# A change to a kernel

A Trainium2 kernel in raw Bass. Each change is traced through the code before it is run; then its result is given, and at the end why.

## The inputs

From the reference program:

~~~python
D_MODEL = 2048
BATCH = 1
SEQ = 256
DEPTH = 1
N_DIFF_HEADS = 8
DIFF_QK_DIM = 64
DIFF_V_DIM = 2 * DIFF_QK_DIM
N_DSA_HEADS = 8
DSA_HEAD_DIM = 128
N_IDX_HEADS = 16
IDX_DIM = 64
INDEX_TOPK = 256
D_FF = ((8 * D_MODEL // 3 + 255) // 256) * 256
ROPE_THETA = 500000.0
ROPE_FRACTION = 4
Q_BLOCK = 128
ADA_CHUNKS = 6
RMS_EPS = 1e-6
DIFF_Q = N_DIFF_HEADS * 2 * DIFF_QK_DIM
DIFF_K = N_DIFF_HEADS * 2 * DIFF_QK_DIM
DIFF_V = N_DIFF_HEADS * DIFF_V_DIM
DSA_Q = N_DSA_HEADS * DSA_HEAD_DIM
DSA_K = DSA_HEAD_DIM
DSA_V = DSA_HEAD_DIM
IDX_Q = N_IDX_HEADS * IDX_DIM
IDX_K = IDX_DIM
IDX_W = N_IDX_HEADS
PROJ_SIZES = (DIFF_Q, DIFF_K, DIFF_V, DSA_Q, DSA_K, DSA_V, IDX_Q, IDX_K, IDX_W)
PROJ_TOTAL = sum(PROJ_SIZES)
MIX_WIDTH = DIFF_V + N_DSA_HEADS * DSA_HEAD_DIM
GRID_W = 64
N_META = 16
EPS = 1e-6
NEG_INF = -1e30
NA_HEADS = 8
NA_HEAD_DIM = 128
NA_WIN_ROWS = 8
NA_WIN_COLS = 16
NA_COL_BLOCK = 16
NA_KEY_COLS = NA_COL_BLOCK + NA_WIN_COLS
MLA_HEADS = 8
MLA_Q_RANK = 512
def setup_inputs(seed=0):
    out = dict(first_inputs(seed))
    for name, value in second_inputs(seed + 1).items():
        if name != "x":
            out[name + "_2"] = value
    return out
def setup_inputs(seed=0):
    import zlib
    import numpy as np
    out = dict(_drawn_inputs(seed))
    spreads = {}
    factors = {'g_ffn_post': 3.429,
     'lambda_q1': 8.0,
     'na_q_g_2': 3.783,
     'na_k_g_2': 3.006,
     'na_meta_bias_2': 11.905,
     'mla_cq_g_2': 4.405,
     'mla_q_g_2': 4.319,
     'mla_k_g_2': 4.763,
     'conv_b_2': 30.433,
     'na_rpb_2': 5.655,
     'na_out_g_2': 2.758,
     'mla_out_g_2': 2.79,
     'ffn_norm_g_2': 4.083}
    for name, (base, spread) in spreads.items():
        noise = np.random.default_rng([zlib.crc32(name.encode()), seed]).standard_normal(out[name].shape)
        drawn = base * np.exp(spread * noise) if base else spread * noise
        out[name] = __import__('jax').numpy.asarray(drawn.astype(out[name].dtype))
    for name, factor in factors.items():
        out[name] = (out[name] * factor).astype(out[name].dtype)
    return out
~~~

## The kernel

This version passes the check below. Parts that the changes do not touch are left out, as marked.

~~~python
from contextlib import ExitStack
import math
import numpy as np
import concourse.bass as bass
from concourse import mybir
from concourse.alu_op_type import AluOpType as ALU
F32 = mybir.dt.float32
F32R = mybir.dt.float32r
I32 = mybir.dt.int32
ACT = mybir.ActivationFunctionType
AX = mybir.AxisListType.X
P = 128
D = 2048
KT = D // P
S = 256
META = 16
N2 = S + META
# ... lines 18 to 28 left out
NA_SCALE = 128 ** -0.5
# ... lines 30 to 39 left out
C_ID, C_RA, C_RB, C_RX, C_RM, C_COL, C_J = 0, 128, 256, 384, 640, 704, 768
# ... lines 41 to 79 left out
    first = np.clip(q - 8, 0, 48)
# ... lines 81 to 98 left out
BLOCKS_NA = BLOCKS_UP + 4
# ... lines 100 to 103 left out
FREED_NA = BLOCKS_NA - 11
# ... lines 105 to 148 left out
        for ins in links:
# ... lines 150 to 152 left out
def program(nc, a):
    with ExitStack() as ctx:
# ... lines 155 to 173 left out
        x_hi = place("x_hi", [P, KT, N2], F32R)
# ... lines 175 to 196 left out
        rstd_rows = place("rstd_rows", [16, N2])
# ... lines 198 to 203 left out
        mbias8 = place("mbias8", [8, META + 1])
# ... lines 205 to 253 left out
        bank = [ctx.enter_context(nc.psum_tensor(f"bank{i}", [P, COLS], F32)) for i in range(8)]
        ident = cst[:, C_ID:C_ID + P]
# ... lines 256 to 262 left out
        tile_done = sem("tile_done")
        bank_freed = sem("bank_freed")
# ... lines 265 to 281 left out
        n_sq, n_col, n_rstd, n_bc, n_app, n_hi, n_lo = (sem("norm_" + s) for s in (
            "squared", "summed", "rstd", "spread", "applied", "high", "low"))
        r_sin, r_cos, r_sum, r_out = sem("rope_sin"), sem("rope_cos"), sem("rope_summed"), sem("rope_copied")
        v_turned, v_copied = sem("v_turned"), sem("v_copied")
# ... lines 286 to 291 left out
        m_query, m_scored, m_masked, m_exp, m_normed, m_turned, m_copied, m_out, m_taken = (
# ... lines 293 to 296 left out
        lat_high, lat_low = sem("latent_high"), sem("latent_low")
# ... lines 298 to 310 left out
        norms, at = {}, dict(sq=0, col=0, presum=0, norm=0, group=0, use=0, split=0)
        def norm(name, n, dim, groups, uses, split=False, presum=None, given=None, shared=None, direct=0,
                 column=False):
            norms[name] = dict(n=n, dim=dim, groups=groups, uses=uses, split=split, presum=presum, given=given,
                               shared=shared, direct=direct, column=column or presum is not None or given is not None,
                               first=dict(at))
            tiles = 0 if given is not None else sum(len(g) for g in groups) + (shared is not None)
# ... lines 318 to 321 left out
            at["group"] += len(groups) if uses else 0
            at["use"] += len(uses)
            at["split"] += len(uses) if split else 0
        def g_col(v, rows=P):
            return vec[0:rows, v:v + 1]
        def one(rows=P):
# ... lines 328 to 335 left out
        norm("attn_pre", S, D, [[x_res[:, t, 0:S] for t in range(KT)]],
             [(0, x_res[:, t, 0:S], gain[:, 0, t:t + 1], x_hi[:, t, 0:S], x_lo[:, t, 0:S],
               mod[:, SH_A + t:SH_A + t + 1]) for t in range(KT)], True, given=x_sum)
        norm("diff", S, P, [[dout[:, h, :]] for h in range(8)],
             [(h, dout[:, h, :], lamv[:, 7:8], x_hi[:, h, 0:S], x_lo[:, h, 0:S], None) for h in range(8)], True)
# ... lines 341 to 343 left out
        norm("ffn_pre", S, D, [[x_res[:, t, 0:S] for t in range(KT)]],
             [(0, x_res[:, t, 0:S], gain[:, 0, t:t + 1], x_hi[:, t, 0:S], x_lo[:, t, 0:S],
# ... lines 346 to 349 left out
        norm("mix", N2, D, [[x_res[:, t, :] for t in range(KT)]],
             [(0, x_res[:, t, :], g_col(V_MIX + t), x_hi[:, t, :], x_lo[:, t, :], None) for t in range(KT)], True,
             column=True)
        for part, first_tile in (("na_q0", 0), ("na_q1", 4), ("na_k0", 8), ("na_k1", 12)):
# ... lines 354 to 356 left out
        latents = [proj2[:, T2_CQ + t, :] for t in range(6)]
        norm("latent", N2, 512, [latents[0:4], latents[4:6] * 2],
             [(t // 4, latents[t], g_col(V_CQG + t if t < 4 else V_CKVG + t - 4), latents[t]) for t in range(6)])
        norm("na_out", NC, 1024, [[na_out[:, t, :] for t in range(8)]],
             [(0, na_out[:, t, :], g_col(V_NAOUT + t), x_hi[:, t, 0:NC], x_lo[:, t, 0:NC], None)
# ... lines 362 to 365 left out
        norm("mla_out", NC, 1024, [[mla_out[:, t, :] for t in range(8)]],
             [(0, mla_out[:, t, :], g_col(V_MLAOUT + t), x_hi[:, 8 + t, 0:NC], x_lo[:, 8 + t, 0:NC], None)
              for t in range(8)], True, mla_out_ssq, direct=1)
        norm("ffn2", NC, D, [[x_res[:, t, 0:NC] for t in range(KT)]],
             [(0, x_res[:, t, 0:NC], g_col(V_FFN + t), x_hi[:, t, 0:NC], x_lo[:, t, 0:NC], None)
# ... lines 371 to 377 left out
        def square_ring(name):
            return sq if name == "diff" else sq_wide if norms[name]["n"] == N2 and name != "mix" else sq4
        def column_bank(b):
            return bank[(7, 6, 4)[b]]
        def sum_bank(name):
            return bank[5 if name == "diff" else 7]
        def spread_row(name, g, rows, n):
            if name == "diff":
# ... lines 386 to 392 stand in the diff
                                       "split": len(n["uses"]), "col": 1 if n["presum"] is not None else
                                       sum(len(g) for g in n["groups"]) + (n["shared"] is not None)}[what]
        def pair(k):
            return rope1[:, k, :].unsqueeze(1).broadcast_to([P, 2, S])
# ... lines 397 to 528 left out
        def _(pool):
# ... lines 530 to 545 left out
            def presum_blocks(name, buf, freed):
                n = norms[name]["n"]
                with pool.Fori(0, 3) as i:
                    added_up.enter(i, 4)
                    chain.n.enter(i, 4)
                    for m in range(4):
                        pool.wait_ge(bank_freed, 4 + 4 * freed + i * 4 + m + 1)
# ... lines 553 to 587 left out
            def rotate_cos(which, after):
                steps, first = TURNS[which]
                after()
                for j, (src, _, cos, _, _, _) in enumerate(steps):
                    r = first + j
                    if r >= 2:
                        pool.wait_ge(r_out, r - 1)
                    pool.tensor_tensor(rope_at(rope_buf(which, 1, src), r, src), src, cos,
                                       ALU.mult).then_inc(r_cos, 1)
            def add_branch(name, branch, first):
                for t in range(KT):
                    if t in DVE_ADDS:
                        continue
                    pool.wait_ge(n_app, norms[name]["first"]["use"] + t + 1)
                    pool.tensor_tensor(x_res[:, t, 0:S], x_res[:, t, 0:S], branch[:, t, :],
                                       ALU.add).then_inc(added, 1)
            for r, (src, sin, cos, _, _, _) in enumerate(turns1):
                pool.wait_ge(rows_in[r], 16 * (2, 8, 8, 8, 4)[r])
                if r >= 2:
                    pool.wait_ge(r_sum, r - 1)
                    pool.wait_ge(r_out, r - 1)
# ... lines 609 to 638 left out
            for k in range(6):
                pool.wait_ge(lat_high, k + 1)
                pool.tensor_tensor(x_lo[:, 8 + k, :], latents[k], x_hi[:, 8 + k, :], ALU.subtract).then_inc(lat_low, 1)
            def presum_heads(name, out, g0, meta):
                presum_start(name)
                pool.wait_ge(m_taken, meta)
                for h in range(7):
                    pool.wait_ge(h_taken, g0 + h + 1)
# ... lines 647 to 653 left out
            rotate_cos("query", lambda: pool.wait_ge(bank_freed, 4 + 4 * (FREED_IN2 + 4)))
            pool.wait_ge(tile_done, 4 + 4 * BLOCKS_UP)
            pool.wait_ge(n_col, norm_end("na_out", "col"))
# ... lines 657 to 666 left out
        def _(act):
            d, su, t, ad, ur = Count(), Count(), Count(4), Count(), Count()
            def split(width=UK * COLS, skip=0, used=0, tiles=None):
# ... lines 670 to 676 left out
                act.activation(w_hi[ps][:, 0:width], raw[slot][:, 0:width], ACT.Copy).then_inc(hi_ready, 1)
# ... lines 678 to 688 left out
            def take(m, fn, inc=1):
                act.wait_ge(tile_done, t.value(m + 1))
                fn(bank[m]).then_inc(bank_freed, inc)
# ... lines 692 to 724 left out
            for g in range(KT // 2):
                act.wait_ge(x_turned, g + 1)
                act.activation(x_res[:, 2 * g:2 * g + 2, 0:S], bank[g % 2][:, :].rearrange(
                    "p (t n) -> p t n", t=2), ACT.Copy).then_inc(x_copied, 1)
            def take_row(s):
# ... lines 730 to 734 left out
                act.activation(ada_acc[:, :], bank[7][:, :], ACT.Copy).then_inc(ada_rows, 1)
            def take_columns(s):
                act.wait_ge(ada_cols, s + 1)
                act.activation(mod[:, 4 * ADA_ORDER[s]:4 * ADA_ORDER[s] + 4], bank[7][:, 0:4],
                               ACT.Copy).then_inc(ada_copied, 1)
            def take_ada(sums=bank[4][:, 0:4]):
                act.wait_ge(ada_cols, ad.value(1))
                act.activation(mod[:, bass.ds(ad.value() * 4, 4)], sums, ACT.Copy).then_inc(ada_copied, 1)
# ... lines 743 to 749 left out
            act.dma_start(mbias[:, :, 1:META + 1], src.unsqueeze(0).broadcast_to([P, 8, META])).then_inc(mb_in, 16)
            act.dma_start(mbias8[:, 1:META + 1], src).then_inc(mb_in, 16)
# ... lines 752 to 777 left out
            def highs(name, k0=0, k1=KT):
                n = norms[name]
                for k, (_, _, _, hi, _, shift) in list(enumerate(n["uses"]))[k0:k1]:
                    act.wait_ge(n_app, n["first"]["use"] + k + 1)
# ... lines 782 to 791 left out
            def scatter(r, rows, tiles, src, one=None):
                act.wait_ge(r_out, r + 1)
# ... lines 794 to 799 left out
            def rope_rows(n):
                done = {3: 2, 4: 3, 6: 5, 8: 7, 10: 9}
                if n in done:
                    act.wait_ge(bank_freed, 4 + 4 * (33 + done[n]))
# ... lines 804 to 807 left out
                elif n == 4:
                    gather(1, 16, T_IQ, rows_iq)
                elif n == 6:
                    gather(2, 16, T_DQ, rows_d[:, 0:2, :])
                elif n == 7:
                    act.wait_ge(r_out, 1)
# ... lines 814 to 817 left out
                elif n == 8:
                    gather(3, 16, T_DK, rows_d[:, 2:4, :])
                elif n == 9:
                    scatter(1, 16, T_IQ, rows_iq)
                elif n == 10:
                    scatter(2, 16, T_DQ, rows_d[:, 0:2, :])
                    gather(4, 32, T_SQ, rows_sq)
            for u in range(44):
# ... lines 826 to 837 left out
                if part == 0:
                    tail = in1_width(n) < COLS
                    for m, rows in enumerate(TAIL1 if tail else FOUR):
                        take(m, lambda b: act.activation(proj[0:rows, 4 * ORDER_IN1[n] + m, :], b[0:rows, 0:S],
                                                         ACT.Copy), 2 if tail and m == 2 else 1)
# ... lines 843 to 849 left out
            for h in range(16):
# ... lines 851 to 856 left out
                elif h == 8:
# ... lines 858 to 876 left out
            def copy_turned(g):
# ... lines 878 to 883 left out
                if g < 16:
                    act.activation(turned[:, s, 0:3 * P], bank[4 * s + 2][:, 0:3 * P], ACT.Copy).then_inc(h_copied, 1)
                else:
                    act.activation(turned2[:, s, 0:COLS], bank[4 * s + 2][:, :], ACT.Copy)
                    act.activation(turned2[0:META, s, COLS:COLS + S], bank[4 * s + 3][0:META, 0:S],
                                   ACT.Copy).then_inc(h_copied, 1)
            def take_out(g):
                act.wait_ge(h_out, g + 1)
                b, h = out_bank(g), g % 8
                dst, src = {"diff": (dout[:, h, :], b[:, 0:S]), "dsa": (x_hi[:, 8 + h, 0:S], b[:, 0:S]),
# ... lines 894 to 901 stand in the diff
                        squares("diff", part=g - 8)
                    if g + 1 < g1:
                        exps(g + 1)
                    if g < 16 and g % 4 == 2:
                        take_row(ADA_HEADS + g // 4)
                    if g < 16 and g % 4 == 3:
                        take_columns(ADA_HEADS + g // 4)
                    copy_turned(g)
                    if g > g0:
                        if g == 3:
                            act.wait_ge(rows_back[4], 16 * 4)
                        take_out(g - 1)
                    if g >= 16 and g == g0:
                        meta_turned(g0 // 8 - 2)
                take_out(g1 - 1)
                if g1 > 16:
                    name, out = ("na_out", na_out) if g1 == 24 else ("mla_out", mla_out)
                    act.wait_ge(h_taken, g1)
                    act.wait_ge(m_taken, g1 // 4 - 4)
                    square_into(name, 0, out[:, 7, :])
            heads(0, 16)
            ur.at, ad.at = UNIT_OUT1, ADA_OUT1
            split(tiles=0)
            def take_branch(branch, i, m, ssq):
# ... lines 926 to 928 left out
                take(m, lambda b: act.activation(branch[:, bass.ds(i * 4 + m, 1), :].rearrange(
                    "p a n -> p (a n)"), b[:, 0:S], ACT.Copy))
# ... lines 931 to 947 left out
            def mlp1(i, before=None, with_ada=False):
# ... lines 949 to 956 left out
                for m in range(4):
                    act.wait_ge(up_freed, 4 + i * 4 + m + 1)
                    act.activation(hid_hi[:, bass.ds(i * 4 + m, 1), :].rearrange("p a n -> p (a n)"),
                                   gpad[:, m, 0:S], ACT.Copy).then_inc(hid_high, 1)
# ... lines 961 to 965 left out
            act.dma_start(xmeta[0:1, :], a["meta_tokens_2"][META - 1:META, :]).then_inc(meta_in, 16)
            act.dma_start(xmeta[1:META, :], a["meta_tokens_2"][0:META - 1, :]).then_inc(meta_in, 16)
# ... lines 968 to 973 left out
            for g in range(KT // 8):
                act.wait_ge(x_turned, 8 + g + 1)
                act.activation(x_res[:, 8 * g:8 * g + 8, S:N2], bank[5 + g % 2][:, 0:8 * META].rearrange(
                    "p (t n) -> p t n", t=8), ACT.Copy).then_inc(x_copied, 1)
# ... lines 978 to 981 left out
            def meta_exp(q, n):
                act.wait_ge(m_masked, q + 1)
                act.activation(mrow[:, 0:n], mrow[:, 0:n], ACT.Exp, bias=mstat[:, 0:1],
                               accum_out=mstat[:, 1:2]).then_inc(m_exp, 1)
            def meta_turned(q):
                act.wait_ge(m_turned, q + 1)
                if q == 1:
                    act.activation(mrow_t[:, 0:2, :], bank[6][:, 0:16].rearrange("p (k h) -> p k h", k=2), ACT.Copy)
                act.activation(mrow_t[0:META, 2, :], bank[6][0:META, 16:24], ACT.Copy).then_inc(m_copied, 1)
            def in2_squares(i, name, part=None):
                act.wait_ge(bank_freed, 4 + 4 * (FREED_IN2 - 8 + i))
                squares(name, part=part)
            for i, j in enumerate(ORDER_IN2):
                for q in range(1, 5):
# ... lines 996 to 998 left out
                    if q == 2 and 1 <= i < 7:
                        in2_squares(i, ("na_q0", "na_q1", "na_k0", "na_k1", "latent", "latent")[i - 1],
# ... lines 1001 to 1004 left out
                if i == 7:
                    meta_exp(0, META)
                tail = in2_width(i) < COLS
                for m, rows in enumerate(TAIL2 if tail else FOUR):
                    take(m, lambda b: act.activation(proj2[0:rows, 4 * j + m, :], b[0:rows, 0:N2], ACT.Copy),
                         2 if tail and m == 2 else 1)
                t.at += 4
# ... lines 1012 to 1021 stand in the diff
                    act.wait_ge(tile_done, t.value(m + 1))
                    square_into("mla_q", 4 * j + m, bank[m][0:rows, 0:N2])
                    act.activation(proj2[0:rows, 4 * j + m, :], bank[m][0:rows, 0:N2], ACT.Identity,
                                   scale=g_col(V_MQR, 64) if m % 2 else g_col(V_MQN)).then_inc(bank_freed, 1)
# ... lines 1026 to 1032 left out
            for j in range(4):
                if j % 2 == 0:
                    split(tiles=0)
                for m in range(4):
                    h = 2 * j + m // 2
                    take(m, lambda b: act.activation(vv(h) if m % 2 else kn(h), b[:, 0:N2], ACT.Copy))
# ... lines 1039 to 1041 left out
            def out2(_, before=None, prep=False):
                for q in range(2):
# ... lines 1044 to 1046 left out
                    if prep and q == 0:
                        act.wait_ge(bank_freed, 4 + 4 * FREED_UP)
                        squares("mla_k")
                su.at += 1
# ... lines 1051 to 1058 stand in the diff
            act.wait_ge(n_lo, norm_end("mla_out", "split"))
            for m in range(4):
                act.wait_ge(bank_freed, 4 + 4 * (FREED_NA + 3) + m + 1)
                square_into("ffn2", m, x_res[:, 12 + m, 0:NC])
            def mlp2(i, before=None):
                split_block(4, before=before)
                for m in range(4):
                    act.wait_ge(hid_low, (i + 11) * 4 + m + 1)
                    act.wait_ge(tile_done, t.value(m + 1))
                    act.activation(gpad[:, m, 0:1], bank[m][:, S:S + 1], ACT.Copy)
                    act.activation(gpad[:, m, 1:S + 1], bank[m][:, 0:S], ACT.Copy).then_inc(bank_freed, 1)
# ... lines 1070 to 1077 left out
                for m in range(4):
                    act.wait_ge(up_freed, 4 + (i + 11) * 4 + m + 1)
                    act.activation(hid_hi[:, bass.ds(i * 4 + m, 1), :].rearrange("p a n -> p (a n)"),
                                   gpad[:, m, 0:S], ACT.Copy).then_inc(hid_high, 1)
# ... lines 1082 to 1090 left out
            for q in range(8):
# ... lines 1092 to 1094 left out
                act.activation(out_tok[:, q % 2, :], bank[4 + q % 2][:, :], ACT.Copy).then_inc(y_copied, 1)
# ... lines 1096 to 1101 left out
        def _(dve):
# ... lines 1103 to 1164 left out
            def statistics(name, half=None):
                n = norms[name]
                first, cols, groups = n["first"], n["n"], len(n["groups"])
# ... lines 1168 to 1176 left out
                if half != 1:
# ... lines 1178 to 1181 left out
                    elif n["column"]:
                        dve.wait_ge(n_col, norm_end(name, "col"))
                        chain(*[dve.tensor_scalar(v[0:bn, b:b + 1], column_bank(b)[0:bn, 0:1], 1.0 / n["dim"], EPS,
                                                  ALU.mult, ALU.add) for b, (_, bn) in enumerate(blocks(cols))])
                    else:
                        dve.wait_ge(n_col, norm_end(name, "col"))
# ... lines 1188 to 1203 left out
            def apply(name, k0=0, k1=None, add=False):
# ... lines 1205 to 1215 left out
                for k, use in list(enumerate(n["uses"]))[k0:k1]:
# ... lines 1217 to 1224 left out
                    dve.scalar_tensor_tensor(dst, src, gcol, spread_row(name, g, rows, n["n"]), ALU.mult,
                                             ALU.mult).then_inc(n_app, 1)
                    if add and k - 1 in DVE_ADDS:
                        dve.wait_ge(n_app, first["use"] + k)
# ... lines 1229 to 1259 left out
            def add_rows(r):
# ... lines 1261 to 1263 left out
                dve.tensor_tensor(src, turned_at(r, src), rope_at(rope_c, r, src), ALU.add).then_inc(r_out, 1)
            ur.at = in1_unit(0, 0)
            rest(UK * in1_width(0))
            for u in range(44):
# ... lines 1268 to 1273 left out
                if u == 11:
                    dve.wait_ge(bank_freed, 4 + 4 * 11)
                if part:
                    tail = in1_width(n) < COLS
                    for m, rows in enumerate(TAIL1 if tail else FOUR):
                        t_ = proj[0:rows, 4 * ORDER_IN1[n] + m, :]
                        dve.wait_ge(tile_done, 4 + 4 * u + m + 1)
                        dve.tensor_tensor(t_, t_, bank[m][0:rows, 0:S], ALU.add).then_inc(
                            bank_freed, 2 if tail and m == 2 else 1)
# ... lines 1283 to 1291 left out
            def take_values(first, count, width, dst, meta=None):
                for j in range(count):
                    dve.wait_ge(v_turned, first + j + 1)
                    b = value_bank(first + j)
                    if meta is not None:
                        dve.tensor_copy(meta(j), b[0:META, 2 * P:3 * P])
                    dve.tensor_copy(dst(j), b[:, 0:2 * P].rearrange("p (k c) -> p k c", k=2)).then_inc(v_copied, 1)
            dve.wait_ge(bank_freed, BLOCKS_IN1 * 4 + 4)
# ... lines 1300 to 1332 left out
            def mask(g):
# ... lines 1334 to 1347 left out
                if what == "na":
                    links = []
                    for b in range(2):
                        rows = bias_na[:, h, 2 - 2 * b:6 - 2 * b, :].rearrange("p r c -> p (r c)")
                        links.append(dve.scalar_tensor_tensor(sh[:, b, 0:S], bank[4 * s + b][:, 0:S], NA_SCALE, rows,
                                                              ALU.mult, ALU.add))
                        links.append(dve.scalar_tensor_tensor(sh[:, b, S:N2], bank[4 * s + b][:, S:N2], NA_SCALE,
                                                              mbias[:, h, 0:META], ALU.mult, ALU.add))
# ... lines 1356 to 1386 left out
            def take_low(g):
                if kind(g) != "dsa":
                    return
                h = g - 8
# ... lines 1391 to 1404 stand in the diff
                    if meta >= 0 and g == g0 + 1:
                        meta_take(meta)
                    if g < 7:
                        topk_beside(g)
                    if g > g0:
                        take_turned(g - 1)
                    if g > g0 + 1:
                        take_low(g - 2)
                take_turned(g1 - 1)
                take_low(g1 - 2)
                take_low(g1 - 1)
            heads(0, 16)
# ... lines 1417 to 1432 left out
            dve.wait_ge(bank_freed, 4 + 4 * BLOCKS_OUT1)
# ... lines 1434 to 1456 left out
            dve.wait_ge(bank_freed, 4 + 4 * (FREED_IN2 - 8))
# ... lines 1458 to 1471 left out
                    diag = zr[0:64, :, :].rearrange("p a b -> p (a b)")[:, 0:64:9]
                    ins = dve.tensor_copy(diag, rows_r)
                ins.then_inc(m_query, 1)
            def meta_mask(q, n):
# ... lines 1476 to 1482 stand in the diff
                chain(dve.tensor_reduce(mstat[:, 2:3], row, AX, ALU.max))
                dve.tensor_scalar(mstat[:, 0:1], mstat[:, 2:3], -1.0, None, ALU.mult).then_inc(m_masked, 1)
            def meta_normalise(q, n):
# ... lines 1486 to 1492 left out
            def values2(first, j0):
                take_values(first, 4, 2, lambda j: vtok2[:, 0:2, j0 + j, :], lambda j: vtok2[0:META, 2, j0 + j, :])
            for i in range(8):
                for q in range(1, 5):
# ... lines 1497 to 1499 left out
                    if i == 1 and q >= 2:
                        bias_tiles(2 * q - 4)
                    elif 2 <= i < 6:
# ... lines 1503 to 1509 stand in the diff
                    elif i == 7 and q == 1:
                        meta_query(0, proj2[:, 0:8, S], None)
                        dve.wait_ge(mb_in, 32)
                        chain(dve.tensor_copy(mbias[:, :, 0], mbias[:, :, META]))
                        chain(dve.tensor_copy(mbias8[:, 0:1], mbias8[:, META:META + 1]))
                    elif i == 7 and q == 2:
                        apply("latent")
# ... lines 1517 to 1524 stand in the diff
                dve.tensor_tensor(rope_at(rope_s2, r, src), src, sin, ALU.mult).then_inc(r_sin, 1)
            def rope_add(r):
                src = (turns2k + turns2q)[r - len(turns1)][0]
                dve.wait_ge(r_sum, r + 1)
                dve.wait_ge(r_cos, r + 1)
                dve.tensor_tensor(src, turned_at(r, src), rope_at(rope_c2, r, src), ALU.add).then_inc(r_out, 1)
            R2 = len(turns1)
# ... lines 1532 to 1534 left out
            dve.wait_ge(lat_high, 6)
# ... lines 1536 to 1541 left out
            rope_sin(R2)
# ... lines 1543 to 1545 left out
            dve.wait_ge(bank_freed, 4 + 4 * (FREED_IN2 + 4))
            rope_sin(R2 + 1)
            rest()
            rope_add(R2)
            rope_sin(R2 + 2)
# ... lines 1551 to 1587 stand in the diff
                    apply("mla_k", 0, 8)
                else:
                    apply("mla_k", 8, 16)
            def onto_residual(i, m, first, b):
# ... lines 1592 to 1594 left out
                dve.tensor_tensor(t_, t_, bank[m][:, 0:b], ALU.add).then_inc(bank_freed, 1)
# ... lines 1596 to 1602 left out
                    if beside:
                        beside(i, q + 1)
                for m in range(4):
                    onto_residual(i, m, 4 * first, NC)
# ... lines 1607 to 1613 stand in the diff
                out2(i, BLOCKS_NA)
            statistics("ffn2")
            dve.wait_ge(cleared, 7)
            def mlp2(i, before=None):
# ... lines 1618 to 1624 left out
                for m in range(4):
                    rest()
                    dve.wait_ge(bank_freed, 4 + 4 * FREED_OUT2 + i * 4 + m + 1)
# ... lines 1628 to 1655 left out
        def _(pe):
# ... lines 1657 to 1664 left out
            def dense(units, rows, hi, lo, n, cols=None, width=COLS, step=1, last_unit=True, base=0, ready=None,
                      bank7=None, tile_ready=None):
                cols = cols or [P * m for m in range(len(rows))]
                for j, (k0, nk) in enumerate(units):
# ... lines 1669 to 1673 left out
                    for m, r in enumerate(rows):
                        if j == 0:
                            free, c_ = (up_freed, up) if base else (bank_freed, t)
# ... lines 1677 to 1681 left out
                        for k in range(nk):
                            a0 = j == 0 and k == 0
                            if tile_ready and m == 0:
                                pe.wait_ge(n_lo, norms[tile_ready]["first"]["split"] + 4 * j + k + 1)
# ... lines 1686 to 1700 left out
            def xs(n):
                return (lambda k: x_hi[:, k, 0:n]), (lambda k: x_lo[:, k, 0:n])
# ... lines 1703 to 1705 left out
            pe.transpose(bank[6][:, 0:P], packs[:, 0, :], ident).then_inc(packs_turned, 1)
            def ada_quarter(s, q):
# ... lines 1708 to 1721 left out
                elif q == 3:
# ... lines 1723 to 1733 left out
            for g in range(KT // 2):
                if g >= 2:
                    pe.wait_ge(x_copied, g - 1)
                for j in range(2):
                    for b in range(2):
                        ins = pe.transpose(bank[g % 2][:, S * j + P * b:S * j + P * b + P],
                                           xtok[:, b, P * (2 * g + j):P * (2 * g + j) + P], ident)
# ... lines 1741 to 1748 left out
            def collect(name, part=None):
                n = norms[name]
                first, cols, width, groups = n["first"], n["n"], blocks(n["n"]), len(n["groups"])
                if n["column"]:
# ... lines 1753 to 1756 left out
                    direct = n["direct"] if n["presum"] is not None else len(n["groups"][0])
                    if n["presum"] is not None:
                        pe.wait_ge(n_presum, first["presum"] + 1 + len(n["groups"][0]) - direct)
# ... lines 1760 to 1765 left out
                        if n["presum"] is None or k == direct - 1:
                            ins.then_inc(n_col, 1)
                else:
                    j, last = first["sq"], first["sq"] + sum(len(g) for g in n["groups"]) - (n["shared"] is None)
# ... lines 1770 to 1775 stand in the diff
                        for src in group:
                            if part is not None and g != part:
                                j += 1
                                continue
                            pe.wait_ge(n_sq, j + 1)
                            rows, c = src.shape[0], C_BAND + 15 - g
                            pe.matmul(sum_bank(name)[0:groups, 0:cols], cst[0:rows, c:c + groups],
# ... lines 1783 to 1785 left out
                    if n["shared"] is not None:
                        pe.wait_ge(n_sq, j + 1)
                        rows = n["shared"].shape[0]
                        pe.matmul(sum_bank(name)[0:groups, 0:cols], one(rows).broadcast_to([rows, groups]),
                                  ring[0:rows, (j - first["sq"]) % ring.shape[1], 0:cols], start=False,
                                  stop=True).then_inc(n_col, 1)
            def spread(name, g0=0, g1=None):
                n = norms[name]
                first, cols, width, groups = n["first"], n["n"], blocks(n["n"]), len(n["groups"])
                used = [u[0] for u in n["uses"]]
                pe.wait_ge(n_rstd, first["norm"] + 1)
                for g in range(g0, groups if g1 is None else g1):
                    if g >= 4 and name != "diff":
                        pe.wait_ge(n_app, first["use"] + len([u for u in used if u <= g - 4]))
                    if n["column"]:
                        for b, (b0, bn) in enumerate(width):
                            ins = pe.matmul(spread_row(name, 0, P, cols)[:, b0:b0 + bn], rstd[0:bn, b:b + 1].broadcast_to([bn, P]),
                                            ident[0:bn, 0:bn], start=True, stop=True)
                    else:
                        ins = pe.matmul(spread_row(name, g, P, cols), ident[0:groups, g:g + 1].broadcast_to([groups, P]),
                                        rstd_rows[0:groups, 0:cols], start=True, stop=True)
# ... lines 1807 to 1810 left out
            def quarters(name, skip=0):
                n = norms[name]
# ... lines 1813 to 1816 left out
            def rotate_rows(r):
                src, _, _, rot, _, dst = turns1[r]
                pe.wait_ge(r_sin, r + 1)
                if r >= 2:
                    pe.wait_ge(r_out, r - 1)
# ... lines 1822 to 1831 left out
            for u in range(44):
                part, n = divmod(u, 11)
                if n == 0:
                    pe.wait_ge(n_lo, norms["attn_pre"]["first"]["split"] + 4 * part + 4)
# ... lines 1836 to 1852 left out
                if u == 10:
                    pe.wait_ge(vec_in, 16 * VEC_LOADS)
                    for j in range(3):
                        ins = pe.transpose(bank[6][:, P * j:P * j + P], packs[:, 1 + j, :], ident)
                    ins.then_inc(packs_turned, 1)
            def rotate(which):
                steps, first = TURNS[which]
                for j, (src, _, _, rot, idn, dst) in enumerate(steps):
                    r = first + j
                    pe.wait_ge(r_sin, r + 1)
                    if r >= 2:
                        pe.wait_ge(r_out, r - 1)
# ... lines 1865 to 1873 left out
            def turn_values(first, tiles, meta, beside=None):
                for j, src in enumerate(tiles):
                    v = first + j
                    if v >= 2:
                        pe.wait_ge(v_copied, v - 1)
                    b = value_bank(v)
                    if meta:
                        pe.transpose(b[0:META, 2 * P:3 * P], src[:, S:N2], ident)
                    for k in range(2):
                        ins = pe.transpose(b[:, P * k:P * k + P], src[:, P * k:P * k + P], ident)
                    ins.then_inc(v_turned, 1)
                    if beside is not None:
                        beside(j)
            ada_quarter(ADA_INDEX, 0)
            pe.wait_ge(bank_freed, BLOCKS_IN1 * 4 + 4)
            turn_values(0, [proj[:, T_DV + h, :] for h in range(8)] + [proj[:, T_SV, :]], False,
                        lambda j: ada_quarter(ADA_INDEX, j // 3 + 1) if j % 3 == 1 else None)
            pe.wait_ge(r_out, 4)
            for b in range(2):
                ins = pe.transpose(bank[5][:, P * b:P * b + 80], proj[0:80, T_IK, P * b:P * b + P],
                                   ident[0:80, 0:80])
            ins.then_inc(iw_turned, 1)
            pe.wait_ge(v_copied, 9)
            pe.wait_ge(rows_back[0], 16 * 5)
            pe.wait_ge(rows_back[1], 16 * 8)
            for h in range(16):
# ... lines 1900 to 1907 left out
                elif 4 <= h < 8:
                    ada_quarter(ADA_INDEX + 1, h - 4)
                elif h == 10:
# ... lines 1911 to 1939 left out
            def turn(g):
# ... lines 1941 to 1952 left out
                else:
                    for m in range(2):
                        sh = sheets2[:, g % 3, m, :]
                        pe.transpose(b2[:, P * m:P * m + P], sh[:, 0:P], ident)
                        pe.transpose(b2[:, S + P * m:S + P * m + P], sh[:, P:2 * P], ident)
                        ins = pe.transpose(b3[0:META, P * m:P * m + P], sh[:, S:N2], ident)
                ins.then_inc(h_turned, 1)
            def out(g):
# ... lines 1961 to 1964 left out
                elif g >= 2:
# ... lines 1966 to 1974 left out
                else:
# ... lines 1976 to 1978 left out
                    ins = pe.matmul(o, vtok2[0:META, 2, h, :], turned2[0:META, s, 2 * S:3 * S], start=False,
                                    stop=True)
                ins.then_inc(h_out, 1)
            def meta_out(q, n):
                pe.wait_ge(m_normed, q + 1)
                i8 = ident[0:8, 0:8]
# ... lines 1985 to 1987 left out
                pe.transpose(bank[6][0:META, 16:24], mrow[:, n - META:n], i8).then_inc(m_turned, 1)
                pe.wait_ge(m_copied, q + 1)
                for h in range(8):
                    for k in range(0 if q else 2, 3):
                        rows = META if k == 2 else P
# ... lines 1993 to 2001 stand in the diff
                    if g >= 16 and g == g0 + 1:
                        pe.wait_ge(m_taken, g0 // 4 - 2)
                    turn(g)
                    if g >= 16 and g == g0:
                        meta_out(g0 // 8 - 2, META if g0 == 16 else N2)
                    if g > g0:
                        out(g - 1)
                    if g < 16:
                        s = ADA_HEADS + g // 4
                        if g % 4 < 2:
                            ada_quarter(s, 2 * (g % 4))
                            ada_quarter(s, 2 * (g % 4) + 1)
                        elif g % 4 == 2:
                            ada_columns(s)
                    if kind(g) == "dsa":
                        collect("diff", g - 8)
                out(g1 - 1)
# ... lines 2019 to 2021 left out
            heads(0, 16)
            pe.wait_ge(h_low, 8)
            def diff_normed(j):
                if j == 1:
                    spread("diff")
                elif j > 1:
                    pe.wait_ge(n_lo, norms["diff"]["first"]["split"] + 4 * (j - 1))
# ... lines 2029 to 2055 left out
            for g in range(KT // 8):
                for j in range(8):
                    c = P * (8 * g + j)
                    ins = pe.transpose(bank[5 + g % 2][:, META * j:META * j + META], xmeta[:, c:c + P],
                                       ident[0:META, 0:META])
# ... lines 2061 to 2065 left out
            V2 = [proj2[:, T2_V + h, :] for h in range(8)]
            def meta_scores(q, n, out):
                pe.wait_ge(m_query, q + 1)
                for h in range(8):
                    key = proj2[:, T2_K + h, N2 - n:N2] if q == 0 else kn(h)
                    ins = pe.matmul(out[0:8, 0:n], zq[:, h, :], key, start=h == 0, stop=h == 7 and q == 0)
                if q:
                    for h in range(8):
                        ins = pe.matmul(out[0:8, 0:n], zr[0:64, h, :], kr(h), start=False, stop=h == 7)
                ins.then_inc(m_scored, 1)
            def in2_beside(i, q):
# ... lines 2077 to 2083 left out
                        pe.matmul(bank[4 + j % 2][:, :], cst[:, C_J:C_J + P], src, start=True, stop=True).then_inc(
                            bias_turned, 1)
                elif 2 <= i < 6:
                    name = ("na_q0", "na_q1", "na_k0", "na_k1")[i - 2]
# ... lines 2088 to 2113 stand in the diff
                pe.wait_ge(r_out, r - 1)
                pe.matmul(turned_at(r, dst), rot, rope_at(rope_s2, r, src), start=True, stop=True).then_inc(r_sum, 1)
            R2 = len(turns1)
            pe.wait_ge(lat_high, 6)
            pe.wait_ge(lat_low, 6)
            pe.wait_ge(h_taken, 23)
            for j in range(4):
# ... lines 2121 to 2129 left out
                elif j == 3:
                    rotate2(R2)
            kv = (lambda k: x_hi[:, 12 + k, :]), (lambda k: x_lo[:, 12 + k, :])
            for j in range(4):
                dense([(0, 2)], FOUR, *kv, N2, cols=[512 * (j % 2) + P * m for m in range(4)], width=1024,
                      last_unit=j % 2 == 1)
# ... lines 2136 to 2149 stand in the diff
                    pe.wait_ge(n_rstd, norms["mla_q"]["first"]["norm"] + 1)
# ... lines 2151 to 2173 stand in the diff
            for i in range(1, 4):
                dense(K16[2:4], FOUR, *xs(NC), NC)
            sums("ffn2")
            def mlp2(i, tile_ready=None):
# ... lines 2178 to 2183 left out
            pe.wait_ge(bank_freed, 4 + 4 * FREED_ALL)
            for q in range(8):
                if q >= 2:
                    pe.wait_ge(y_copied, q - 1)
                for j in range(4):
                    ins = pe.transpose(bank[4 + q % 2][:, P * j:P * j + P],
                                       x_res[:, 4 * (q % 4) + j, P * (q // 4):P * (q // 4) + P], ident)
# ... lines 2191 to 2210 left out
~~~

## The check

Each version is built for the chip and then run in the instruction-level simulator with its race detector on. The run must end, and the outputs must be finite and agree with the reference within bounds. A version can fail by a data race, a semaphore race, a deadlock, NaN or inf, wrong values, a read of memory that it has not written, or a refusal by the build. The simulator fills memory that was never written with NaN and refuses most reads of bytes that still belong to an earlier tile. The race detector takes semaphore waits and drains, with what follows from them, as order. Queue order serves between TensorE's matmuls and transposes, except in the row-tile case below; on another engine it does not order a compute instruction's write after an earlier compute instruction's read, whatever the distance. It also counts as data races, when nothing orders them, two engines on one PSUM bank and 32-partition quadrant, reads included; two matmuls from different row tiles of one tiling mode into one bank and quadrant; and two Pool instructions in which different Q7 cores both read or both write the same 16 partitions, the cores being counted from each operand's start partition. A wait on an engine's compute instruction covers its earlier compute instructions. Most reads of SBUF or PSUM bytes last written under another tensor's name are refused, padding included.

## Change 1, to the kernel above

~~~diff
--- before.py
+++ after.py
@@ -386,7 +386,7 @@
                 return bank[4 + g // 2][0:rows, S * (g % 2):S * (g % 2) + n]
             if name == "na_out":
                 return bank[6][0:rows, 0:n]
-            return bank[5 if len(norms[name]["groups"]) == 1 else 4 + g % 4][0:rows, 0:n]
+            return bank[5 if len(norms[name]["groups"]) == 1 else 7 - g % 4][0:rows, 0:n]
         def norm_end(name, what):
             n = norms[name]
             return n["first"][what] + {"norm": 1, "group": len(n["groups"]), "use": len(n["uses"]),
@@ -894,8 +894,10 @@
                             "na": (na_out[:, h, 0:S], b[:, S:2 * S]),
                             "mla": (mla_out[:, h, 0:S], b[:, S:2 * S])}[kind(g)]
                 act.activation(dst, src, ACT.Copy).then_inc(h_taken, 1)
-            def heads(g0, g1):
+            def heads(g0, g1, lead=None):
                 exps(g0)
+                if lead:
+                    lead()
                 for g in range(g0, g1):
                     if kind(g) == "dsa":
                         act.wait_ge(h_taken, g - 7)
@@ -1012,10 +1014,11 @@
                 if i == 0:
                     act.wait_ge(n_lo, norm_end("mix", "split"))
                     act.dma_start(tmp[0:64, 1, :], a["positions_2"][0:1, :].broadcast_to([64, N2])).then_inc(pos2_in, 16)
-            for k in range(6):
-                act.wait_ge(n_app, norms["latent"]["first"]["use"] + k + 1)
-                act.activation(x_hi[:, 8 + k, :], latents[k], ACT.Copy).then_inc(lat_high, 1)
-            heads(16, 24)
+            def latents_high():
+                for k in range(6):
+                    act.wait_ge(n_app, norms["latent"]["first"]["use"] + k + 1)
+                    act.activation(x_hi[:, 8 + k, :], latents[k], ACT.Copy).then_inc(lat_high, 1)
+            heads(16, 24, latents_high)
             def take_queries(j):
                 for m in range(4):
                     rows = 64 if m % 2 else P
@@ -1051,8 +1054,7 @@
                 t.at += 4
             for i in range(4):
                 out2(i, prep=i == 1)
-            meta_exp(1, N2)
-            heads(24, 32)
+            heads(24, 32, lambda: meta_exp(1, N2))
             out2(0, lambda q: highs("mla_out", 4 * q - 4, 4 * q))
             for i in range(1, 4):
                 out2(i)
@@ -1391,14 +1393,14 @@
                 dve.wait_ge(h_taken, g + 1)
                 dve.tensor_tensor(x_lo[:, 8 + h, 0:S], out_bank(g)[:, 0:S], x_hi[:, 8 + h, 0:S],
                                   ALU.subtract).then_inc(h_low, 1)
-            def heads(g0, g1):
+            def heads(g0, g1, lead=None):
                 meta, keys = g0 // 8 - 2, META if g0 == 16 else N2
-                if meta == 1:
-                    meta_mask(meta, keys)
                 mask(g0)
                 for g in range(g0, g1):
                     if g + 1 < g1:
                         mask(g + 1)
+                    if g == g0 and lead:
+                        lead()
                     if meta >= 0 and g == g0:
                         meta_normalise(meta, keys)
                     normalise(g)
@@ -1476,7 +1478,7 @@
                 dve.wait_ge(m_scored, q + 1)
                 row = mrow[:, 0:n]
                 if q == 0:
-                    chain(dve.scalar_tensor_tensor(row, bank[7][0:8, 0:n], NA_SCALE, mbias8[:, 0:META], ALU.mult,
+                    chain(dve.scalar_tensor_tensor(row, bank[4][0:8, 0:n], NA_SCALE, mbias8[:, 0:META], ALU.mult,
                                                    ALU.add))
                 else:
                     chain(dve.tensor_scalar(row, bank[7][0:8, 0:n], rq_meta, None, ALU.mult))
@@ -1503,7 +1505,7 @@
                         name = ("na_q0", "na_q1", "na_k0", "na_k1")[i - 2]
                         if q < 3:
                             statistics(name, q - 1)
-                        elif q == 3:
+                        elif q == 4:
                             apply(name)
                     elif i == 6 and q >= 3:
                         statistics("latent", q - 3)
@@ -1517,8 +1519,7 @@
                     elif i == 7 and q == 3:
                         meta_mask(0, META)
                         values2(9, 0)
-            values2(13, 4)
-            heads(16, 24)
+            heads(16, 24, lambda: values2(13, 4))
             def rope_sin(r):
                 src, sin = (turns2k + turns2q)[r - len(turns1)][0:2]
                 dve.wait_ge(r_sum, r - 1)
@@ -1551,37 +1552,29 @@
             apply("na_out", 4, 8)
             rest()
             statistics("mla_q")
-            rope_add(R2 + 1)
-            rope_sin(R2 + 3)
-            rope_add(R2 + 2)
-            rope_sin(R2 + 4)
             def out2_beside(i, q):
+                if i < 2 and q:
+                    r = R2 + 4 * i + 2 * q
+                    rope_add(r - 1)
+                    if r + 1 <= R2 + 8:
+                        rope_sin(r + 1)
+                    rope_add(r)
+                    if r + 2 <= R2 + 8:
+                        rope_sin(r + 2)
                 if i == 0 and q == 1:
-                    rope_add(R2 + 3)
-                    rope_sin(R2 + 5)
-                    rope_add(R2 + 4)
-                    rope_sin(R2 + 6)
                     values2(17, 0)
-                elif i == 0 and q == 2:
-                    rope_add(R2 + 5)
-                    rope_sin(R2 + 7)
-                    rope_add(R2 + 6)
-                    rope_sin(R2 + 8)
                 elif i == 1 and q == 0:
                     values2(21, 4)
                 elif i == 1 and q == 2:
-                    rope_add(R2 + 7)
-                    rope_add(R2 + 8)
-                elif i < 2 or q == 0:
-                    return
-                elif i == 2 and q == 1:
                     dve.wait_ge(rq_turned, 1)
-                    turned_q = bank[4][:, 0:16].rearrange("p (b h) -> p b h", b=2)
+                    turned_q = bank[6][:, 0:16].rearrange("p (b h) -> p b h", b=2)
                     dve.tensor_scalar(rq, turned_q, MLA_SCALE, None, ALU.mult)
                     dve.tensor_scalar(rq_neg, turned_q, -MLA_SCALE, None, ALU.mult)
                     dve.tensor_scalar(rq_meta, rstd_rows[0:8, S:S + 1], MLA_SCALE, None, ALU.mult).then_inc(rq_ready, 1)
                     dve.wait_ge(rq_ready, 1)
                     statistics("mla_k", 0)
+                elif i < 2 or q == 0 or (i == 2 and q == 2):
+                    return
                 elif i == 2:
                     statistics("mla_k", 1)
                 elif q == 1:
@@ -1607,7 +1600,7 @@
             for i in range(4):
                 out2(i, BLOCKS_UP, beside=out2_beside)
             meta_query(1, proj2[:, 0:16:2, S], proj2[0:64, 1:16:2, S])
-            heads(24, 32)
+            heads(24, 32, lambda: meta_mask(1, N2))
             statistics("mla_out")
             out2(0, BLOCKS_NA, quarters("mla_out", 2))
             for i in range(1, 4):
@@ -1770,6 +1763,8 @@
                     ring = square_ring(name)
                     if name in ("mla_q", "mla_k"):
                         pe.wait_ge(n_rstd, first["norm"])
+                    elif name in ("na_q1", "na_k0", "na_k1", "latent"):
+                        pe.wait_ge(n_app, first["use"] - 3)
                     elif first["use"]:
                         pe.wait_ge(n_app, first["use"])
                     for g, group in enumerate(n["groups"]):
@@ -1993,9 +1988,11 @@
                         ins = pe.matmul(bank[7][:, h:h + 1], vtok2[0:rows, k, h, :], mrow_t[0:rows, k, h:h + 1],
                                         start=k == (0 if q else 2), stop=k == 2)
                 ins.then_inc(m_out, 1)
-            def heads(g0, g1):
+            def heads(g0, g1, lead=None):
                 scores(g0)
                 scores(g0 + 1)
+                if lead:
+                    lead()
                 for g in range(g0, g1):
                     if g + 2 < g1:
                         scores(g + 2)
@@ -2088,26 +2085,27 @@
                     if q == 0:
                         pe.wait_ge(bias_ready, 6)
                         collect(name)
-                    elif q == 2:
+                    elif q == 3:
                         spread(name)
                 elif i == 6 and q in (0, 2):
                     collect("latent", q // 2)
                 elif i == 7 and q == 1:
                     spread("latent")
                 elif i == 7 and q == 2:
-                    meta_scores(0, META, bank[7])
+                    meta_scores(0, META, bank[4])
                 elif i == 7 and q == 3:
                     pe.wait_ge(bank_freed, 4 + 4 * (FREED_IN2 - 1))
-                    pe.wait_ge(m_masked, 1)
+                    pe.wait_ge(n_app, norm_end("latent", "use"))
                     turn_values(9, V2[0:4], True)
             for i in range(8):
                 dense(K16, TAIL2 if in2_width(i) < COLS else FOUR, *xs(N2), N2, width=in2_width(i),
                       ready=lambda q: in2_beside(i, q), tile_ready="mix" if i == 0 else None)
             pe.wait_ge(bank_freed, 4 + 4 * FREED_IN2)
-            turn_values(13, V2[4:8], True)
-            pe.wait_ge(v_copied, 17)
-            pe.wait_ge(n_app, norm_end("latent", "use"))
-            heads(16, 24)
+            pe.wait_ge(m_masked, 1)
+            def values_behind():
+                turn_values(13, V2[4:8], True)
+                pe.wait_ge(v_copied, 17)
+            heads(16, 24, values_behind)
             def rotate2(r):
                 src, _, _, rot, _, dst = (turns2k + turns2q)[r - len(turns1)]
                 pe.wait_ge(r_sin, r + 1)
@@ -2136,14 +2134,13 @@
                 if j == 1:
                     collect("mla_q", 6)
                     collect("mla_q", 7)
-                    rotate2(R2 + 1)
-                    rotate2(R2 + 2)
             VV = [vv(h) for h in range(8)]
             def out2_beside(i, q):
                 if i == 0:
                     pe.wait_ge(n_lo, norms["na_out"]["first"]["split"] + 4 * q + 4)
-                    rotate2(R2 + 3 + 2 * q)
-                    rotate2(R2 + 4 + 2 * q)
+                if i < 2:
+                    rotate2(R2 + 1 + 4 * i + 2 * q)
+                    rotate2(R2 + 2 + 4 * i + 2 * q)
                 if i == 0 and q == 1:
                     pe.wait_ge(bank_freed, 4 + 4 * FREED_UP)
                     pe.wait_ge(n_app, norm_end("na_out", "use"))
@@ -2151,23 +2148,20 @@
                     turn_values(17, VV[0:4], True)
                 elif i == 1 and q == 0:
                     turn_values(21, VV[4:8], True)
-                    rotate2(R2 + 7)
-                    rotate2(R2 + 8)
                 elif i == 1:
                     pe.wait_ge(v_copied, 25)
                     collect("mla_k")
-                    pe.wait_ge(r_out, R2 + 9)
                     for b in range(2):
-                        ins = pe.transpose(bank[4][:, 8 * b:8 * b + 8], rstd_rows[0:8, P * b:P * b + P], ident[0:8, 0:8])
+                        ins = pe.transpose(bank[6][:, 8 * b:8 * b + 8], rstd_rows[0:8, P * b:P * b + P], ident[0:8, 0:8])
                     ins.then_inc(rq_turned, 1)
                 elif i == 3:
                     pe.wait_ge(rq_ready, 1)
+                    pe.wait_ge(r_out, R2 + 9)
                     spread("mla_k", 4 * q, 4 * q + 4)
             for i in range(4):
                 dense(K16[0:2], FOUR, *xs(NC), NC, ready=lambda q: out2_beside(i, q))
             pe.wait_ge(n_app, norm_end("mla_k", "use"))
-            meta_scores(1, N2, bank[7])
-            heads(24, 32)
+            heads(24, 32, lambda: meta_scores(1, N2, bank[7]))
             pe.wait_ge(h_taken, 32)
             sums("mla_out")
             dense(K16[2:4], FOUR, *xs(NC), NC, tile_ready="mla_out")
~~~

### Trace

1. The diff, in order.
 - `spread_row`: several-group norms go from bank `4 + g % 4` to `7 - g % 4`.
 - ACT `heads` gains `lead`, run after `exps(g0)`. It carries the six latent highs (heads 16) and `meta_exp(1)` (heads 24).
 - DVE `heads` runs `lead` after `mask(g0 + 1)`: `values2(13, 4)` and `meta_mask(1)`.
 - `meta_mask(0)` reads bank 4 instead of 7.
 - DVE `apply(na_*)` moves from q=3 to q=4; the PE spread moves from q=2 to q=3.
 - DVE and PE rope steps R2+1 to R2+8 are spread over out2 blocks 0 and 1.
 - The rq transposes move from bank 4 to bank 6, and `statistics("mla_k", 0)` to (1,2).
 - PE `collect` waits for `first["use"] - 3` for na_q1, na_k0, na_k1 and latent.
 - PE `heads` runs `lead` after two scores; `turn_values(9)` waits for the latent applies instead of `m_masked`.

2. Spread banks: groups 0,1,2,3 now use 7,6,5,4. The sum bank is also 7. Can the spread of group 0 overwrite sums still being read? `spread` first does `pe.wait_ge(n_rstd, first["norm"] + 1)`, and the statistics consume bank 7 before that value exists. Group 4 of mla_k returns to bank 7 and waits for the uses of group 0. No overlap here.

3. The relaxed collect: for na_q1, the preceding norm na_q0 has four uses, one per head tile, so `first["use"] - 3` means its first use is applied. That use read group 0, bank 7. The collect writes only bank 7; the remaining applies read 6, 5 and 4, which are other banks. For latent, the preceding norm is na_k1, with the same arithmetic. Could the next spread overwrite bank 6, 5 or 4 still being read? It waits for the new `n_rstd`; DVE reaches those statistics at q=1,2 of the following block, for latent at q=3,4, after `apply(name)` at q=4 of the previous one. The `n_rstd` increment line is left out, but it depends on those statistics. `rstd_rows` is likewise rewritten only after the previous apply, whose last use needed the last spread matmul. Closed.

4. Does the move to q=4 block anything? PE for i=2 spreads at ready(3); DVE has both halves done by q=2. DVE applies at (2,4), before block 2 is finished. PE at (3,0) waits for one of those uses and DVE does not need PE's block 3 to deliver it. The last na norm is applied at (5,4), and latent collects at (6,0). No cycle.

5. Meta scores in bank 4: `meta_scores(0, META, bank[4])` waits `m_query >= 1`, a DVE increment at (7,1), after the na_k1 apply read bank 4 at (5,4). DVE reads it at (7,3) after `m_scored`. The next PE write is `scores(17)`, bank 4·1+0; `pe.wait_ge(m_masked, 1)` stands before `heads(16, ...)`. The latent spreads use 7 and 6 and so do not touch 4.

6. Which banks does `value_bank` give? Its body is left out. The old order ran values 9 to 16 before waiting for the latent applies, which then read 4 and 5, and waited `m_masked` while scores sat in 7. The new order waits `norm_end("latent", "use")` first, which frees 7 and 6. Both fit values in 6 and 7. `values_behind` runs after scores 16 (banks 0,1) and 17 (4,5). It ends with `v_copied >= 17`, before `turn(16)` and before `out(16)` reads `vtok2`. Meta's bank 6 and 7 writes also follow it.

7. Cross wait in heads 16: DVE needs `mask(16)`, `mask(17)`, then values 13 to 16. PE issues both scores before those transposes. ACT does `exps(16)`, then waits for latent applies done at (7,2). `x_hi[:, 8 + k, :]` is overwritten only after ACT has taken the last in2 block, so its dense reads are over. Pool then subtracts after `lat_high`. No mutual wait.

8. Heads 24: PE issues scores 24 and 25, then bank 7 meta scores, after all mla_k applies. DVE does masks 24, 25, `meta_mask`, then `meta_normalise`, which needs ACT's `meta_exp`; ACT does that right after `exps(24)`, before `exps(25)`. Bank 7 is reused by `turn(25)`, behind `m_taken`. This also closes.

9. Rope by hand. DVE has done sin R2+1 and R2+2 and add R2.
 - PE (0,0): rotates +1 and +2; the latter needs `r_out >= R2+1`, met by add R2.
 - DVE (0,1): add1, sin3, add2, sin4. PE (0,1): rotates 3, 4, which need adds through 2.
 - DVE (0,2): add3, sin5, add4, sin6. PE (1,0): rotates 5, 6.
 - DVE (1,1): r=R2+6, add5, sin7, add6, sin8. PE (1,1): rotates 7, 8, needing `r_out >= R2+7`, met by add6.
 - DVE (1,2): r=R2+8, add7, add8; both sin guards fail.
 All eight steps appear once and in order. Pool's cosines wait `r_out >= r-1` and are met one step behind.

10. Values against rope: DVE (0,1) reaches `values2(17)` after add2 and sin4, exactly what PE's rotates 3 and 4 need before its transposes. At (1,0), PE rotates 5 and 6 without new DVE work, then turns 21 to 24 while DVE takes them. Closed.

11. Block 1, q=1: ACT's `squares("mla_k")` may block on its ring until PE collects. PE collects after rotates 7 and 8, which need DVE (1,1), after the first unit's lows only. DVE's second unit is not needed. The split lines before the squares are left out, but `prep and q == 0` places them within the first unit.

12. rq: bank 6 is written after `v_copied >= 25`, so the value reads are over; the collect writes 7. DVE waits `rq_turned`, reads, and waits `rq_ready` before `statistics("mla_k", 0)` rewrites `rstd_rows`; half 1 follows at (2,1), (2,2) returns. PE at i=3 waits `rq_ready` and `r_out >= R2+9` before spreading into 7,6,5,4, which covers the last rope reads too.

13. Forecast: no fault is found. The riskiest new access is the bank 7 collect beside unfinished applies, closed by `pe.wait_ge(n_app, first["use"] - 3)` together with the reversed bank order. Residual doubt lies in the unseen bodies of `value_bank` and the rope buffers. The version should pass.

Verdict before the run: it passes the check (chance of passing: 82 in 100).

### Result

The version failed with a data race.

~~~text
PsumBankConflict: PSUM bank conflict (core 0): PE WRITE(bank0) and the earlier DVE READ(bank0) both use PSUM bank 0, partitions 0-31, and nothing orders them: the earlier instruction is DVE instruction #1384 and engine PE is only synchronized with DVE instructions through #1383.
Prior Instruction I-6844 : DVE TensorTensor wait:S[tile_done]>=377 out=[dt.float32@x_res_57_set+3264:[[4352, 128], [1, 258]]] in=[dt.float32@x_res_57_set+3264:[[4352, 128], [1, 258]], dt.float32@bank0_set:[[512, 128], [1, 258]]] op=AluOpType.add  update:S[bank_freed]++1
Current Instruction I-16342 :  PE Matmult wait:S[head_masked]>=23 out=[dt.float32@bank0_set:[[512, 128], [1, 272]]] in=[dt.float32@proj2_130_set+4352:[[11696, 128], [1, 272]], dt.float32@proj2_130_set:[[11696, 128], [1, 128]]] start_tensor_calc=True stop_tensor_calc=False tile_size=(128, 128) tile_position=(0, 0) 
~~~

## Trying a fix

The message sets the PE matmul that starts a score in bank 0 (`head_masked>=23`, 272 columns) against a DVE add into `x_res` from bank 0. The add's offset 3264 is 12 times 272, so it is tile 12, and `tile_done>=377` is 4 + 4·93 + 1: m = 0 of block i = 3 of the first out2. PE is synchronized only through #1383, and that add is #1384. Before the change, `meta_scores(1, N2, bank[7])` ran first and waited for `m_query`, raised after all four blocks' adds. As a lead it runs after `scores(24)` and `scores(25)`, so that incidental order is gone; the `n_app` wait covers only the mla_k applies. A repair must make PE wait for the last frees before its first score. `4 + 4 * FREED_NA` counts them: ACT's ffn2 squares build on it. The wait on `4 + 4 * FREED_IN2` already guards heads 16. Waiting for `m_query` here would also hold the scores behind `meta_query(1)`.

~~~diff
--- before.py
+++ after.py
@@ -2162,4 +2162,5 @@
                 dense(K16[0:2], FOUR, *xs(NC), NC, ready=lambda q: out2_beside(i, q))
             pe.wait_ge(n_app, norm_end("mla_k", "use"))
+            pe.wait_ge(bank_freed, 4 + 4 * FREED_NA)
             heads(24, 32, lambda: meta_scores(1, N2, bank[7]))
             pe.wait_ge(h_taken, 32)
~~~

The wait covers every release of the first out2, including the reported add and the three after it, so banks 0 to 3 are free before `scores(24)`. DVE issues those adds before `meta_query(1)` and needs nothing from the new scores, so no cycle arises. The count rests on FREED_NA marking the start of the second out2, as the ffn2 squares indicate. The remaining risk is another order that the old `m_query` wait supplied inside a left-out head body. Chance of passing: 88 in 100.

The patched version passed the check.

The run confirms that this wait supplies the missing order, and it shows no second fault; the patched version was not run on a chip. The patch cures the race and keeps the lead. It gives up overlap of the first scores with the last adds, those in banks 2 and 3 included. The try's "covers only the mla_k applies" is too narrow: that wait also covers every DVE instruction before them.

## Why change 1 failed

The deciding rule is the check's own: two engines on one PSUM bank and quadrant need an order, and queue order on PE gives none against DVE. Until the change, `pe.wait_ge(m_query, q + 1)` gave it. On a chip, the Trainium skill's PSUM page says, such a pair at once raises `PSUM_COLLISION` and the reader mostly gets wrong data; a late add could also read scores instead of its tile. Neither was measured for this kernel.

The trace in hindsight. Step 8 went wrong in its conclusion, "This also closes." Its order, "PE issues scores 24 and 25, then bank 7 meta scores, after all mla_k applies", is true but not enough. It traced bank 7 and the mutual waits, and never asked who had last read the banks that the first two scores write.

The printed code showed it. Step 5 had already placed `scores(17)` in bank 4, which puts `scores(24)` in bank 0 by the same pattern. DVE's `out2` ends with `onto_residual(i, m, 4 * first, NC)` on `bank[m]`, after its `beside` calls, so the `n_app` wait stops short of the last block's reads. Comparing PE's calls for heads 16 and heads 24 would have shown that only heads 16 had a printed `bank_freed` wait between the last `dense` and the call; the patched version gives heads 24 one too.

Step 13 inherits the miss: its "The version should pass" is false, and it looks for the greatest risk in the bank 7 collect. The rope recount in step 9 holds.

To carry over. When a call that begins with a semaphore wait is moved behind other instructions on its queue, list everything that wait covered, including earlier reads on the signalling engine of PSUM banks the call itself never touches. Check that each instruction now ahead of it that conflicts with one of those accesses is still ordered after it by another wait, its own or an earlier one.
